# A change to a kernel

A Trainium2 kernel in raw Bass. Each change is traced through the code before it is run; then its result is given, and at the end why.

## The inputs

From the reference program:

~~~python
D_MODEL = 1024
BATCH = 1
SEQ = 256
DEPTH = 1
DEC_BATCH = 1
DEC_SEQ = 1024
PAST_LEN = 256
GRID_W = 64
EPS = 1e-6
D_HY = 512
HY_SHORT = 3
N_BANDS = 8
FILT_EMB = 1 + 2 * N_BANDS
FILT_HID = 64
DECAY_SLOW = -math.log(1e-2) / 1.5
DECAY_FAST = -math.log(1e-2) / 0.3
D_FN = 512
N_FN_GROUPS = 4
FN_GROUP = D_FN // N_FN_GROUPS
D_RG = 1024
N_RG_BLOCKS = 8
RG_BLOCK = D_RG // N_RG_BLOCKS
RG_CONV = 4
RG_C = 8.0
D_FF = -(-8 * D_MODEL // (3 * 256)) * 256
D_IN = 3 * D_HY + D_FN + 2 * D_RG + 3 * D_MODEL
SPLITS = (3 * D_HY, 3 * D_HY + D_FN, 3 * D_HY + D_FN + D_RG, 3 * D_HY + D_FN + 2 * D_RG)
kernel_name = 'hybrid_hyena_fnet_rglru_prefix_step'
_drawn_inputs = setup_inputs
def setup_inputs(seed: int = 0) -> dict:
    key = jax.random.key(seed)
    ks = iter(jax.random.split(key, 48))
    def nrm(shape, scale):
        return jax.random.normal(next(ks), shape, jnp.float32) * scale
    D = D_MODEL
    lam_u = jax.random.uniform(next(ks), (DEPTH, 2, D_RG), jnp.float32, 0.9, 0.999)
    return {
        'x_prompt': nrm((BATCH, SEQ, D), 1.0),
        'x_sample': nrm((DEC_BATCH, DEC_SEQ, D), 1.0),
        'c': nrm((DEC_BATCH, D), 1.0),
        'state_rglru': nrm((DEC_BATCH, DEPTH, 2, D_RG), 0.5),
        'c_ctx': nrm((D,), 1.0),
        'norm1_g': 1.0 + nrm((DEPTH, D), 0.02),
        'norm2_g': 1.0 + nrm((DEPTH, D), 0.02),
        'w_ada': nrm((DEPTH, D, 6 * D), 0.5 * D ** -0.5),
        'b_ada': nrm((DEPTH, 6 * D), 0.01),
        'w_in': nrm((DEPTH, D, D_IN), D ** -0.5),
        'hy_conv_w': nrm((DEPTH, HY_SHORT, 3 * D_HY), HY_SHORT ** -0.5),
        'hy_conv_b': nrm((DEPTH, 3 * D_HY), 0.01),
        'hy_f_w1': nrm((DEPTH, FILT_EMB, FILT_HID), FILT_EMB ** -0.5),
        'hy_f_b1': nrm((DEPTH, FILT_HID), 0.1),
        'hy_f_w2': nrm((DEPTH, FILT_HID, FILT_HID), FILT_HID ** -0.5),
        'hy_f_b2': nrm((DEPTH, FILT_HID), 0.1),
        'hy_f_w3': nrm((DEPTH, FILT_HID, 4 * D_HY), FILT_HID ** -0.5),
        'hy_f_freq': 1.0 + nrm((DEPTH, FILT_HID), 0.1),
        'hy_bias': nrm((DEPTH, 2, D_HY), 0.1),
        'w_a': nrm((DEPTH, D_HY, D), D_HY ** -0.5),
        'w_b': nrm((DEPTH, D_FN, D), D_FN ** -0.5),
        'rg_conv_w': nrm((DEPTH, RG_CONV, D_RG), RG_CONV ** -0.5),
        'rg_conv_b': nrm((DEPTH, D_RG), 0.01),
        'rg_wr': nrm((DEPTH, 2, N_RG_BLOCKS, RG_BLOCK, RG_BLOCK), RG_BLOCK ** -0.5),
        'rg_br': nrm((DEPTH, 2, D_RG), 0.01),
        'rg_wi': nrm((DEPTH, 2, N_RG_BLOCKS, RG_BLOCK, RG_BLOCK), RG_BLOCK ** -0.5),
        'rg_bi': nrm((DEPTH, 2, D_RG), 0.01),
        'rg_lam': jnp.log(lam_u) - jnp.log1p(-lam_u),
        'w_c': nrm((DEPTH, D_RG, D), D_RG ** -0.5),
        'w_o': nrm((DEPTH, D, D), D ** -0.5),
        'w_gu': nrm((DEPTH, D, 2 * D_FF), D ** -0.5),
        'w_down': nrm((DEPTH, D_FF, D), D_FF ** -0.5),
        'final_g': 1.0 + nrm((D,), 0.02),
    }
def setup_inputs(seed=0):
    import zlib
    import numpy as np
    out = dict(_drawn_inputs(seed))
    spreads = {}
    factors = {'state_rglru': 8.0,
     'norm1_g': 3.687,
     'norm2_g': 8.0,
     'rg_br': 29.325,
     'rg_bi': 26.166,
     'final_g': 7.554,
     'rg_conv_b': 6.258}
    for name, (base, spread) in spreads.items():
        noise = np.random.default_rng([zlib.crc32(name.encode()), seed]).standard_normal(out[name].shape)
        drawn = base * np.exp(spread * noise) if base else spread * noise
        out[name] = __import__('jax').numpy.asarray(drawn.astype(out[name].dtype))
    for name, factor in factors.items():
        out[name] = (out[name] * factor).astype(out[name].dtype)
    return out
~~~

## The kernel

This version passes the check below. Parts that the changes do not touch are left out, as marked.

~~~python
import math
from contextlib import ExitStack
import numpy as np
import concourse.bass as bass
from concourse import mybir
F32 = mybir.dt.float32
F32R = mybir.dt.float32r
ALU = mybir.AluOpType
ACT = mybir.ActivationFunctionType
AX_X = mybir.AxisListType.X
P = 128
D = 1024
KD = D // P
LAT, CTX = 1024, 256
T = LAT + CTX
NL, NC = LAT // P, CTX // P
NT = NL + NC
PIECES = [(0, 512, 0), (512, 1024, 0), (1024, 1280, 1)]
SEQS = [(0, LAT, 0), (LAT, T, 1)]
D_HY = 512
CH = D_HY // P
# ... lines 22 to 24 left out
RG_C = 8.0
FILT_EMB, FILT_HID = 17, 64
FH = 9 + 3
# ... lines 28 to 30 left out
ROWS_FIRST = ADA_FIRST // 2
QUAD, QUADS = 32, 4
FIRST_MIX = 3
MIX_BANKS = 5
V_N1, V_N2, V_FG, V_BADA = 0, KD, 2 * KD, 3 * KD
V_HY = V_BADA + 48
V_LAM = V_HY + 64
V_HB = V_LAM + 2 * KD
V_SEL = V_HB + 8
V_ALL = V_SEL + 2
R_CONV, R_CONVB, R_BR, R_BI, R_ST = 512, 516, 517, 519, 521
R_ALL = 523
TILES_L1, TILES_L2, TILES_L3 = 16, 16, 24
TILES_A, TILES_C, TILES_O = 4, 8, 8
L2_TILE0 = TILES_L1
# ... lines 46 to 51 stand in the diff
TWO_PI = [6.28125, 0.0019353071795864769]
ROUND = 1.5 * 2.0 ** 23
PI_BELOW = 3.1415925
SCRATCH = [("hy_s", (16, P, T)), ("k_s", (8, P, 2 * FH * P)), ("gate_s", (24, P, T)), ("za_s", (CH, P, T)),
# ... lines 56 to 133 left out
        for out, terms, first in ((w[i], terms_w, None), (x[i], terms_x, temp(12 + s))):
            sums.append((out, [(a, c) for a, c in terms if abs(c) > 1e-9], first))
    for k in range(4):
        for out, terms, first in sums:
# ... lines 138 to 151 left out
        self.eng, self.sem, self.n = eng, sem, 0
# ... lines 153 to 197 left out
def places(buf, width, first=0):
# ... lines 199 to 214 left out
        part = 0 if "re" in name else 1
# ... lines 216 to 228 left out
def build_program(nc, dr):
    ctx = ExitStack()
    with ctx:
        def sem(name):
            return ctx.enter_context(nc.semaphore(name))
        def sb(stack, name, shape, dt=F32):
            return stack.enter_context(nc.sbuf_tensor(name, shape, dt))
# ... lines 236 to 238 left out
        st = ExitStack()
# ... lines 240 to 244 left out
        h_hi = sb(ctx, "h_hi", [P, KD, T], F32R)
        h_lo = sb(ctx, "h_lo", [P, KD, T], F32R)
        vec = sb(ctx, "vec", [P, V_ALL])
        mod = sb(ctx, "mod", [P, 48, 2])
        norm_a = sb(ctx, "norm_a", [P, KD, 2])
        fin = sb(ctx, "fin", [P, KD, 2])
        ones = sb(ctx, "ones", [P, P])
        eps = sb(ctx, "eps", [P, 1])
# ... lines 253 to 256 left out
        sp_w = sb(ctx, "sp_w", [P, 6, 2 * KD])
        sp_pos = sb(ctx, "sp_pos", [P, 2 * KD])
        sp_neg = sb(ctx, "sp_neg", [P, 2 * KD])
        cvec = sb(ctx, "cvec", [P, KD, 2])
        csilu = sb(ctx, "csilu", [P, KD, QUAD])
        banks = ctx.enter_context(nc.psum_tensor("ps", [P, 8 * 512], F32))
        ps = [banks[:, 512 * b:512 * b + 512] for b in range(8)]
# ... lines 264 to 271 left out
        st = ExitStack()
        x_in = sb(st, "x_in", [P, KD, T])
        x_sq_sum = sb(st, "x_sq_sum", [P, T])
        x_sq = [sb(st, f"x_sq{s}", [P, T]) for s in range(2)]
        f_bias = sb(st, "f_bias", [P, 2])
        u_t = [sb(st, f"u_t{s}", [P, 512]) for s in range(2)]
        rstd_col = sb(st, "rstd_col", [P, 2 * NT])
# ... lines 279 to 283 left out
        st = ExitStack()
# ... lines 285 to 295 left out
        st = ExitStack()
# ... lines 297 to 306 left out
        st = ExitStack()
# ... lines 308 to 315 left out
        st = ExitStack()
# ... lines 317 to 328 left out
        st.close()
        low_stack = ExitStack()
        z2_hi = sb(low_stack, "z2_hi", [P, 4, T], F32R)
        z2_lo = sb(low_stack, "z2_lo", [P, 4, T], F32R)
# ... lines 333 to 340 stand in the diff
            return side[k % 2][:, a:e]
        st = ExitStack()
        act_hi = sb(st, "act_hi", [P, 2, T], F32R)
        act_lo = sb(st, "act_lo", [P, 2, T], F32R)
        st.close()
        low_stack.close()
# ... lines 347 to 352 stand in the diff
        sq_end = sil
        sq_end_sum = [w_raw[0][:, 0:512], w_raw[0][:, 512:1024], w_raw[1][:, 0:256]]
        vec_in, consts_in, cvec_in = sem("vec_in"), sem("consts_in"), sem("cvec_in")
# ... lines 356 to 364 left out
        side_in = [sem(f"side_in{s}") for s in range(2)]
# ... lines 366 to 370 left out
        split_done = sem("split_done")
        proj_done = [sem(f"proj_done{b}") for b in range(3)]
        proj_free = [sem(f"proj_free{b}") for b in range(3)]
        mix_done = [sem(f"mix_done{b}") for b in range(MIX_BANKS)]
        mix_free = [sem(f"mix_free{b}") for b in range(MIX_BANKS)]
# ... lines 376 to 383 left out
        sp_ready = sem("sp_ready")
        sp_e, sp_l = sem("sp_e"), sem("sp_l")
        sq_ready = sem("sq_ready")
        x_sq_summed = sem("x_sq_summed")
# ... lines 388 to 393 stand in the diff
        ss_ready = sem("ss_ready")
# ... lines 395 to 403 left out
        z_ready = sem("z_ready")
# ... lines 405 to 410 stand in the diff
        f_free = [sem(f"f_free{b}") for b in range(8)]
# ... lines 412 to 415 left out
        FILT_UNIT = (0, 1, 2, 4, 5, 6)
        SQUARES_UNIT = 3
        ROW_UNIT = tuple(range(7, 7 + 2 * ROWS_FIRST, 2))
        TURN_UNIT = tuple(range(8, 8 + 2 * ROWS_FIRST, 2))
        u_setup = MixUnits([0] * MIX_BANKS, 6 + 1 + 2 * ROWS_FIRST)
# ... lines 421 to 426 left out
        out_base = u3.after(CH)
        NORM_BANKS = (1, 2, 3)
        def mix(b):
            return ps[FIRST_MIX + b]
# ... lines 431 to 440 left out
        def _(sp):
            def load_tile(t, slot):
                sp.dma_start(w_raw[slot][:], stream[t]).then_inc(raw_in[slot], 16)
            def load_ahead(t, slot):
                sp.wait_ge(split_done, t + 1)
                load_tile(t + 2, slot)
# ... lines 447 to 528 left out
            def l3_pass(c, last):
                t = 6 * c + L3_TILE0
                for order in range(2):
# ... lines 532 to 537 left out
                    for g in range(3):
# ... lines 539 to 543 left out
                        sp.dma_start(dr["gate_s"][6 * c + j], g_st[:]).then_inc(gate_stored, 16)
# ... lines 545 to 550 left out
            with sp.Fori(0, CH - 1) as c:
                l3_pass(c, False)
            l3_pass(CH - 1, True)
            load_z(3, dr["zb_s"][3])
# ... lines 555 to 561 stand in the diff
                    sp.wait_ge(side_used, n - 9)
                sp.dma_start(side[n % 2][:], src).then_inc(side_in[n % 2], 16)
# ... lines 564 to 570 stand in the diff
                if n % 2:
                    load_ahead(OUT_TILE0 + (n - 5) // 2, (n - 5) // 2 % 2)
            for n in range(12, 16):
                load_z(n, z_src[n])
            for n in range(8):
                load_side(8 + n, gate_src[8 + n])
                load_ahead(OUT_TILE0 + 4 + n, n % 2)
            for n in range(8):
# ... lines 579 to 587 stand in the diff
            for p, (a, e, _) in enumerate(PIECES):
                sp.wait_ge(y_out, KD * (p + 1))
                sp.dma_start(dr["y"][:, :, a:e], x1[:, :, a:e]).then_inc(y_stored, 16)
# ... lines 591 to 593 left out
        def _(pool):
            nc.gpsimd.memset(csilu[:, :, 2:QUAD], 0.0).then_inc(csilu_set, 1)
            nc.gpsimd.memset(ones[:], 1.0).then_inc(consts_set, 1)
            nc.gpsimd.memset(eps[:], EPS).then_inc(consts_set, 1)
# ... lines 598 to 601 left out
            def split(t, slot, hi, lo):
                pool.wait_ge(raw_in[slot % 2], t * 8 + (16 - 8 * (slot % 2)))
                nc.gpsimd.tensor_tensor(hi[:], w_raw[slot % 2][:], zero_col[:].to_broadcast([P, D]),
                                        ALU.add).then_inc(pool_step, 1)
                pool.wait_ge(pool_step, t + 1)
                nc.gpsimd.tensor_tensor(lo[:], w_raw[slot % 2][:], hi[:].bitcast(F32),
                                        ALU.subtract).then_inc(split_done, 1)
            split(0, 0, w_hi[0], w_lo[0])
            split(1, 1, w_hi[1], w_lo[1])
            with pool.Fori(1, OUT_TILE0 // 2 + 1) as m:
# ... lines 612 to 625 stand in the diff
                         (f_done[7], 6 * s), (f_done[7], 6 * s)]
                for q in range(FFN_TILES):
                    pool.wait_ge(*frees[q])
                    split(FFN_TILES * s + (MIX_TILES + q), q, wf_hi[q], wf_lo[q])
        @block.tensor
        def _(pe):
            mm = nc.tensor.matmul
            def split_product(out, w_pair, x_pair, first, last):
                mm(out, w_pair[0], x_pair[0], start=first, stop=False)
                mm(out, w_pair[0], x_pair[1], start=False, stop=False)
                return mm(out, w_pair[1], x_pair[0], start=False, stop=last)
# ... lines 637 to 651 left out
            def mix_unit(units, it, j):
                b = units.bank(j)
                pe.wait_ge(mix_free[b], units.nth(it, j))
                return mix(b), mix_done[b]
# ... lines 656 to 664 left out
            def ada_turn_unit(units, it, j, rows, at, width):
                out, done = mix_unit(units, it, j)
                pe.wait_ge(ada_row_ready, rows)
                for q in range(width // P):
                    ins = mm(out[:, 2 * q:2 * q + 2], ada_row[:, at + q * P:at + (q + 1) * P],
                             vec[:, V_SEL:V_SEL + 2], start=True, stop=True)
                ins.then_inc(done, 1)
            pe.wait_ge(filt1_in, 32)
            for j, (a, e, _) in enumerate(PIECES):
                out, done = mix_unit(u_setup, 0, FILT_UNIT[j])
                mm(out[0:FILT_HID, 0:e - a], f_w1[:, :], feats[:, a:e], start=True, stop=True).then_inc(done, 1)
            pe.wait_ge(consts_set, 3)
            pe.wait_ge(filt_in, 32)
            pe.wait_ge(sin_ready, 1)
# ... lines 679 to 696 stand in the diff
                           rstd_diag[:, a // P:e // P, :].rearrange("p t m -> p (t m)"),
                           start=True, stop=True).then_inc(proj_done[b], 1)
            def fwd_unit(units, it, j, qs, imag, a_buf, mats):
                out, done = mix_unit(units, it, j)
                for s, q in enumerate(qs):
# ... lines 702 to 842 left out
            def wide_tile(t, use, slot):
                pe.wait_ge(split_done, t + 1)
                projection(use, [(w_hi[slot], w_lo[slot])] * KD, h_pairs,
                           [slice(k * P, k * P + P) for k in range(KD)])
            pe.wait_ge(z_split, 4)
            narrow_tiles(OUT_TILE0, use0)
            pe.wait_ge(z_split, 12)
            with pe.Fori(0, 4) as m:
                for s in range(2):
# ... lines 852 to 870 stand in the diff
                            q = 2 * j + up
                            if p == 0:
                                pe.wait_ge(split_done, FFN_TILES * s + (MIX_TILES + q + 1))
                            n = 2 * (2 * p + j) + up
                            pe.wait_ge(f_free[n % 4], 3 * s + (n // 4 + 1))
                            for k in range(KD):
                                if j == 0 and up == 0:
                                    pe.wait_ge(h2_ready, KD * p + k + 1)
                                ins = split_product(ps[n % 4][:, 0:e - a],
# ... lines 880 to 885 stand in the diff
                    for m in range(KD):
# ... lines 887 to 889 left out
                        for j in range(2):
                            ins = split_product(ps[b][:, 0:e - a],
# ... lines 892 to 897 stand in the diff
                mm(ps[p][:, 0:e - a], ones[:], sq_end_sum[p], start=True, stop=True).then_inc(ms3_ready, 1)
        @block.scalar
        def _(act):
            own = Chain(act, act_step)
            fn = nc.scalar.activation
            def take_mix(units, it, j):
                b = units.bank(j)
                act.wait_ge(mix_done[b], units.nth(it, j) + 1)
                return mix(b), mix_free[b]
            def mix_taken(units, it, j):
                act.wait_ge(mix_free[units.bank(j)], units.nth(it, j) + 1)
# ... lines 909 to 913 left out
            def take_filter(layer):
# ... lines 915 to 918 left out
                for j, (a, e, _) in enumerate(PIECES):
                    src, free = take_mix(u_setup, 0, FILT_UNIT[3 * layer + j])
                    fn(arg[0:rows, a:e], src[0:rows, 0:e - a], ACT.Identity, bias=f_bias[0:rows, layer:layer + 1],
                       scale=f_vec[0:rows, 2:3]).then_inc(free, 1)
            for k in range(KD):
                act.wait_ge(x_loaded[k], 16)
                if k >= 3:
                    act.wait_ge(x_sq_summed, k - 2)
# ... lines 927 to 941 stand in the diff
                own(fn(ada_row[:, :], src[:, :], ACT.Copy))
# ... lines 943 to 948 stand in the diff
                a, e, seq = PIECES[p]
                for k in range(KD):
                    act.wait_ge(made, KD * p + k + 1)
                    fn(h_hi[:, k, a:e], u_at(k, a, e), ACT.Identity,
                       bias=mod[:, shift_chunk + k, seq:seq + 1]).then_inc(rounded, 1)
            act.wait_ge(norm_ready, 1)
# ... lines 955 to 970 stand in the diff
                act.wait_ge(proj_done[0], tile + 2)
                act.wait_ge(proj_done[1], tile + 2)
                fn(hout[s][:, 0:LAT], banks[:, 0:LAT], ACT.Identity, bias=vec[:, bass.ds(4 * tile + (V_HY + 3), 1)],
                   scale=vec[:, bass.ds(4 * tile + (V_HY + 1), 1)]).then_inc(hy_base, 1)
                act.wait_ge(vec_in, 16)
                act.wait_ge(proj_done[2], tile + 2)
                fn(hout[s][:, LAT:T], ps[2][:, 0:CTX], ACT.Identity, bias=vec[:, bass.ds(4 * tile + (V_HY + 3), 1)],
                   scale=vec[:, bass.ds(4 * tile + (V_HY + 1), 1)]).then_inc(hy_base, 1)
# ... lines 979 to 1107 left out
            for n in range(16):
                raw, loaded, count, _ = raw_z(n)
                act.wait_ge(loaded, count)
                if n == 12:
                    for b in range(3):
                        act.wait_ge(proj_done[b], use0 + 8)
                dst = h_hi[:, n - 4, :] if 4 <= n < 12 else z2_hi[:, n % 12, :]
                fn(dst, raw[:], ACT.Copy).then_inc(zhi_ready, 1)
            for b in range(3):
                act.wait_ge(proj_done[b], use0 + 16)
# ... lines 1118 to 1142 stand in the diff
                        act.wait_ge(f_done[b], 3 * s + (2 * n // 4 + 1))
                        if n >= 2 or not first:
                            pb, puse = up_bank((n - 2) % 6)
                            act.wait_ge(f_free[pb], 3 * s + (puse + 2 - (3 if n < 2 else 0)))
                        fn(sil[n % 2][:, 0:e - a], ps[b][:, 0:e - a], ACT.Silu).then_inc(f_free[b], 1)
                    if n >= 1:
                        q = n - 1
                        pb, puse = up_bank(q)
                        act.wait_ge(f_free[pb], 3 * s + (puse + 2))
                        a, e, _ = PIECES[q // 2]
                        if not first:
                            v = KD * (q // 2) + KD - 1
                            act.wait_ge(f_done[4 + v % 4], 6 * s + (v // 4 + 1 - 6))
                        fn(act_hi[:, q % 2, a:e], a32[q % 2][:, 0:e - a], ACT.Copy).then_inc(ahi_ready, 1)
# ... lines 1157 to 1175 left out
        def _(dve):
# ... lines 1177 to 1179 left out
            def take_mix(units, it, j):
                b = units.bank(j)
                dve.wait_ge(mix_done[b], units.nth(it, j) + 1)
                return mix(b), mix_free[b]
# ... lines 1184 to 1190 left out
            def sum_square(k):
                dve.wait_ge(sq_ready, k + 1)
                if k >= 2:
                    dve.wait_ge(x_sq_summed, k - 1)
                tt(x_sq_sum[:], x_sq_sum[:], x_sq[k % 2][:], ALU.add).then_inc(x_sq_summed, 1)
            def reduce_angle(layer):
                rows = P if layer else FILT_HID
                for j in range(3):
                    mix_taken(u_setup, 0, FILT_UNIT[3 * layer + j])
                x, n = arg[0:rows, :], turns[0:rows, :]
                own(ts(n, x, 1.0 / (2 * math.pi), ROUND, ALU.mult, ALU.add))
                own(ts(n, n, ROUND, None, ALU.subtract))
# ... lines 1203 to 1212 stand in the diff
            dve.wait_ge(ident_in, 16)
            tt(rstd_diag[:, :, :], ident[:, :].unsqueeze(1).to_broadcast([P, NT, P]),
               rstd_col[:, :].rearrange("p (t s) -> p t s", s=2)[:, :, 0:1].to_broadcast([P, NT, P]),
               ALU.mult).then_inc(diag_ready, 1)
            def ada_add(units, it, j, group, n):
                src, free = take_mix(units, it, j)
                tt(mod[:, bass.ds(2 * group, n), :], src[:, 0:2 * n].rearrange("p (a b) -> p a b", a=n),
                   vec[:, bass.ds(2 * group + V_BADA, n)].unsqueeze(2).to_broadcast([P, n, 2]),
# ... lines 1221 to 1254 stand in the diff
                    own.settle()
                    dve.sem_inc(proj_free[0], 1)
            def norm_scale(gain, scale_chunk):
                for s in range(2):
                    own(stt(norm_a[:, :, s], mod[:, scale_chunk:scale_chunk + KD, s], 1.0,
                            vec[:, gain:gain + KD], ALU.add, ALU.mult))
            def norm_piece(p, x, root, u_at, shift_chunk, made, rounded, ready):
                a, e, seq = PIECES[p]
                for k in range(KD + 1):
                    if k < KD:
                        if KD * p + k >= 2:
                            dve.wait_ge(ready, KD * p + k - 1)
                        stt(u_at(k, a, e), x[:, k, a:e], norm_a[:, k, seq:seq + 1], root, ALU.mult,
                            ALU.mult).then_inc(made, 1)
                    if k:
                        dve.wait_ge(rounded, KD * p + k)
                        stt(h_lo[:, k - 1, a:e], u_at(k - 1, a, e), mod[:, shift_chunk + k - 1, seq:seq + 1],
                            h_hi[:, k - 1, a:e].bitcast(F32), ALU.add, ALU.subtract).then_inc(ready, 1)
            norm_scale(V_N1, KD)
            dve.sem_inc(norm_ready, 1)
            for p, (a, e, seq) in enumerate(PIECES):
                for k in range(KD + 1):
                    n = KD * p + k
# ... lines 1278 to 1284 stand in the diff
                            if k == 0:
                                dve.wait_ge(proj_done[p], 1)
                            stt(u_t[n % 2][:, 0:e - a], x_in[:, k, a:e], norm_a[:, k, seq:seq + 1], ps[p][:, 0:e - a],
                                ALU.mult, ALU.mult).then_inc(u_ready, 1)
                            if k == KD - 1:
                                dve.wait_ge(u_ready, n + 1)
# ... lines 1291 to 1296 stand in the diff
                               ALU.subtract).then_inc(h_ready, 1)
                        else:
# ... lines 1299 to 1305 stand in the diff
                left = vec[:, bass.ds(4 * tile + V_HY, 1)]
                right = vec[:, bass.ds(4 * tile + (V_HY + 2), 1)]
                dve.wait_ge(hy_base, 2 * tile + 2)
                own.add(stt(h[:, 1:LAT], banks[:, 0:LAT - 1], left, h[:, 1:LAT], ALU.mult, ALU.add))
# ... lines 1310 to 1314 left out
                for b in range(3):
                    dve.sem_inc(proj_free[b], 1)
# ... lines 1317 to 1520 left out
            for m in range(KD):
                if m == 0:
                    dve.wait_ge(side_used, KD)
                take_branch(16 + m, m)
# ... lines 1525 to 1557 stand in the diff
                ub, un = (2 * n + 1) % 4, (2 * n + 1) // 4
# ... lines 1559 to 1564 left out
            def gated_remainder(s, n):
                a, e, _ = PIECES[n // 2]
                dve.wait_ge(ahi_ready, 6 * s + (n + 1))
                tt(act_lo[:, n % 2, a:e], a32[n % 2][:, 0:e - a], act_hi[:, n % 2, a:e].bitcast(F32),
                   ALU.subtract).then_inc(act_ready, 1)
            def add_square_end(p, k):
# ... lines 1571 to 1573 left out
                a, e, _ = PIECES[p]
                tt(sq_end_sum[p], sq_end_sum[p], sq_end[k % 2][:, 0:e - a], ALU.add).then_inc(sq3_summed, 1)
# ... lines 1576 to 1582 stand in the diff
                        gated_remainder(s, n - 1)
                dve.wait_ge(act_ready, 6 * s + 6)
                for p, (a, e, seq) in enumerate(PIECES):
                    for m in range(KD):
                        v = KD * p + m
                        b = 4 + v % 4
                        dve.wait_ge(f_done[b], 6 * s + (v // 4 + 1))
                        stt(x1[:, m, a:e], ps[b][:, 0:e - a], mod[:, 5 * KD + m, seq:seq + 1], x1[:, m, a:e],
                            ALU.mult, ALU.add).then_inc(f_free[b], 1)
                        if last and m >= 2:
                            add_square_end(p, m - 1)
                    if last:
                        add_square_end(p, KD - 1)
# ... lines 1596 to 1669 left out
    lam = np.asarray(rg_lam)[0].reshape(2, KD, P).transpose(2, 1, 0).reshape(P, 16)
# ... lines 1671 to 1673 left out
    vec = np.concatenate([columns(np.asarray(norm1_g)[0]), columns(np.asarray(norm2_g)[0]),
                          columns(np.asarray(final_g)), columns(np.asarray(b_ada)[0]), hy, lam,
                          np.asarray(hy_bias)[0].reshape(8, P).T, sel], axis=1)
# ... lines 1677 to 1706 left out
    dr = {k: nc.dram_tensor(f"in_{k}", v.shape, F32, kind="ExternalInput").ap() for k, v in arrays.items()}
    for name, shape in (("y", (P, KD, T)), ("state_out", (P, KD, 2))):
        dr[name] = nc.dram_tensor(f"out_{name}", shape, F32, kind="ExternalOutput").ap()
    for name, shape in SCRATCH:
        dr[name] = nc.dram_tensor(f"scratch_{name}", shape, F32).ap()
# ... lines 1712 to 1716 left out
~~~

## The check

Each version is built for the chip and then run in the instruction-level simulator with its race detector on. The run must end, and the outputs must be finite and agree with the reference within bounds. A version can fail by a data race, a semaphore race, a deadlock, NaN or inf, wrong values, a read of memory that it has not written, or a refusal by the build. The simulator fills memory that was never written with NaN and refuses most reads of bytes that still belong to an earlier tile. The race detector takes semaphore waits and drains, with what follows from them, as order. Queue order serves between TensorE's matmuls and transposes, except in the row-tile case below; on another engine it does not order a compute instruction's write after an earlier compute instruction's read, whatever the distance. It also counts as data races, when nothing orders them, two engines on one PSUM bank and 32-partition quadrant, reads included; two matmuls from different row tiles of one tiling mode into one bank and quadrant; and two Pool instructions in which different Q7 cores both read or both write the same 16 partitions, the cores being counted from each operand's start partition. A wait on an engine's compute instruction covers its earlier compute instructions. Most reads of SBUF or PSUM bytes last written under another tensor's name are refused, padding included.

## Change 1, to the kernel above

~~~diff
--- before.py
+++ after.py
@@ -46,6 +46,9 @@
 L3_TILE0 = L2_TILE0 + TILES_L2
 OUT_TILE0 = L3_TILE0 + TILES_L3
 MIX_TILES = OUT_TILE0 + 2 * TILES_A + TILES_C + TILES_O
+OUT_BANKS = 4
+OUT_ORDER = [list(range(KD)), list(range(KD)), list(range(1, KD)) + [0]]
+NORM_AT = [{2: (0,), 3: (1, 2), 4: (3, 4), 5: (5, 6), 6: (7, 8)}, {2: (0,), 4: (1,), 6: (2,), KD: (3, 4, 5, 6, 7, 8)}]
 FFN_STEPS = FF // 2
 FFN_TILES = 6
 N_TILES = MIX_TILES + FFN_STEPS * FFN_TILES
@@ -333,8 +336,10 @@
         x1 = sb(low_stack, "x1", [P, KD, T])
         st = ExitStack()
         side = [sb(st, f"side{s}", [P, T]) for s in range(2)]
-        sb(st, "under_g_st", [P, 1664])
+        wo_first = [sb(st, "wo_first0", [P, D], F32R)]
+        sb(st, "under_g_st", [P, 1664 - D])
         zraw = [sb(st, f"zraw{s}", [P, T]) for s in range(2)]
+        wo_first.append(sb(st, "wo_first1", [P, D], F32R))
         st.close()
         sq_o, sq_sum = zraw
         def norm2_u(k, a, e):
@@ -347,6 +352,11 @@
         st = ExitStack()
         wf_hi = list(w_hi) + [sb(st, f"wf_hi{s}", [P, D], F32R) for s in range(2, 6)]
         wf_lo = list(w_lo) + [sb(st, f"wf_lo{s}", [P, D], F32R) for s in range(2, 6)]
+        last = ExitStack()
+        wo_last = [sb(last, f"wo_last{s}", [P, D], F32R) for s in range(2)]
+        last.close()
+        wo_hi = [wo_first[0]] + wf_hi + [wo_last[0]]
+        wo_lo = [wo_first[1]] + wf_lo + [wo_last[1]]
         sil = [sb(st, f"sil{s}", [P, 512]) for s in range(2)]
         a32 = [sb(st, f"a32_{s}", [P, 512]) for s in range(2)]
         st.close()
@@ -388,6 +398,7 @@
         rms_ready, diag_ready, norm_ready = sem("rms_ready"), sem("diag_ready"), sem("norm_ready")
         f_bias_set = sem("f_bias_set")
         u_ready, hi_ready, h_ready = sem("u_ready"), sem("hi_ready"), sem("h_ready")
+        u_act = sem("u_act")
         rin_zero = sem("rin_zero")
         hy_base, hy_conved = sem("hy_base"), sem("hy_conved")
         taps_ready, taps_sq = sem("taps_ready"), sem("taps_sq")
@@ -405,6 +416,9 @@
         zhi_ready, z_split = sem("zhi_ready"), sem("z_split")
         side_used = sem("side_used")
         mhi_ready, m_split = sem("mhi_ready"), sem("m_split")
+        x_again = [sem(f"x_again{m}") for m in range(KD)]
+        o_done = [sem(f"o_done{b}") for b in range(OUT_BANKS)]
+        o_free = [sem(f"o_free{b}") for b in range(OUT_BANKS)]
         sq1_ready, sq_summed = sem("sq1_ready"), sem("sq_summed")
         u2_ready, h2_hi, h2_ready = sem("u2_ready"), sem("h2_hi"), sem("h2_ready")
         f_done = [sem(f"f_done{b}") for b in range(8)]
@@ -555,7 +569,7 @@
             sp.wait_ge(za_stored, 16 * (1 + CH))
             sp.wait_ge(gate_stored, 16 * (1 + TILES_L3))
             def load_side(n, src):
-                if 2 <= n < 10 or n >= 26:
+                if 2 <= n < 10:
                     for b in range(3):
                         sp.wait_ge(proj_free[b], OUT_TILE0 + n)
                 elif n >= 10:
@@ -564,7 +578,7 @@
             z_src = [dr["zb_s"][c] for c in range(4)] + [dr["zc_s"][n] for n in range(8)] + \
                     [dr["za_s"][c] for c in range(4)]
             gate_src = [dr["gate_s"][8 + m] for m in range(8)] + [dr["gate_s"][16 + m] for m in range(8)] + \
-                       [dr["gate_s"][m] for m in range(8)] + [dr["x"][m] for m in range(8)]
+                       [dr["gate_s"][m] for m in range(8)]
             for n in range(4, 12):
                 load_z(n, z_src[n])
                 load_side(n - 4, gate_src[n - 4])
@@ -579,9 +593,10 @@
                 load_side(16 + n, gate_src[16 + n])
                 if n % 2:
                     load_ahead(OUT_TILE0 + 12 + n // 2, n // 2 % 2)
-            for n in range(8):
-                load_side(24 + n, gate_src[24 + n])
-                load_ahead(OUT_TILE0 + 16 + n, n % 2)
+            for m in range(KD):
+                sp.wait_ge(m_split, m + 1)
+                sp.dma_start(x1[:, m, :], dr["x"][m]).then_inc(x_again[m], 16)
+                load_ahead(OUT_TILE0 + 16 + m, m % 2)
             with sp.Fori(0, FFN_STEPS * FFN_TILES // 2 - 1) as m:
                 load_ahead(2 * m + MIX_TILES, 0)
                 load_ahead(2 * m + (MIX_TILES + 1), 1)
@@ -612,14 +627,18 @@
                 for s in range(2):
                     pool.wait_ge(proj_done[2], 2 * m + s)
                     split(2 * m + s, s, w_hi[s], w_lo[s])
-            chunks = [2] * TILES_A + [1] * TILES_C + [2] * TILES_A + [1] * TILES_O
+            chunks = [2] * TILES_A + [1] * TILES_C + [2] * TILES_A
             for n in range(2, len(chunks)):
                 t = OUT_TILE0 + n
                 pool.wait_ge(proj_done[2], OUT_TILE0 + 1 + sum(chunks[:n - 1]))
                 split(t, n % 2, w_hi[n % 2], w_lo[n % 2])
+            for m in range(TILES_O):
+                if m in (1, 2):
+                    pool.wait_ge(proj_done[2], OUT_TILE0 + 1 + sum(chunks[:len(chunks) - 2 + m]))
+                split(OUT_TILE0 + len(chunks) + m, m, wo_hi[m], wo_lo[m])
             for q in range(FFN_TILES):
-                if q < 2:
-                    pool.wait_ge(proj_done[2], OUT_TILE0 + 1 + 31 + q)
+                v = 2 * KD + OUT_ORDER[2].index(q + 1)
+                pool.wait_ge(o_done[v % OUT_BANKS], v // OUT_BANKS + 1)
                 split(MIX_TILES + q, q, wf_hi[q], wf_lo[q])
             with pool.Fori(1, FFN_STEPS) as s:
                 frees = [(f_done[0], 3 * s), (f_done[1], 3 * s), (f_done[2], 3 * s), (f_done[3], 3 * s),
@@ -679,18 +698,19 @@
             for j, (a, e, _) in enumerate(PIECES):
                 out, done = mix_unit(u_setup, 0, FILT_UNIT[3 + j])
                 mm(out[:, 0:e - a], f_w2[:, :], h1f[:, a:e], start=True, stop=True).then_inc(done, 1)
-            out, done = mix_unit(u_setup, 0, SQUARES_UNIT)
-            pe.wait_ge(x_sq_summed, KD - 1)
-            for tile in range(NT):
-                ins = mm(out[:, 2 * tile:2 * tile + 2], x_sq_sum[:, tile * P:(tile + 1) * P], ones[:, 0:2],
-                         start=True, stop=True)
-            ins.then_inc(done, 1)
             pe.wait_ge(csilu_set, 2)
             pe.wait_ge(vec_in, 16)
             for r in range(ROWS_FIRST):
                 ada_row_unit(u_setup, 0, ROW_UNIT[r], [2 * r, 2 * r + 1], 16)
+                if r == 0:
+                    out, done = mix_unit(u_setup, 0, SQUARES_UNIT)
+                    pe.wait_ge(x_sq_summed, KD - 1)
+                    for tile in range(NT):
+                        ins = mm(out[:, 2 * tile:2 * tile + 2], x_sq_sum[:, tile * P:(tile + 1) * P], ones[:, 0:2],
+                                 start=True, stop=True)
+                    ins.then_inc(done, 1)
                 ada_turn_unit(u_setup, 0, TURN_UNIT[r], r + 1, 0, 512)
-                if r == 0:
+                if r == 1:
                     pe.wait_ge(diag_ready, 1)
                     for b, (a, e, _) in enumerate(PIECES):
                         mm(ps[b][:, 0:e - a], ones[:],
@@ -852,19 +872,37 @@
                     wide_tile(2 * m + (OUT_TILE0 + 4 + s), 2 * m + (use0 + 8 + s), s)
             pe.wait_ge(z_split, 16)
             narrow_tiles(OUT_TILE0 + 12, use0 + 16)
-            pe.wait_ge(m_split, KD)
-            for m in range(KD):
-                wide_tile(OUT_TILE0 + 16 + m, use0 + 24 + m, m % 2)
-            for p, (a, e, _) in enumerate(PIECES):
+            def norm2_sum(p):
+                a, e, _ = PIECES[p]
                 b = NORM_BANKS[p]
                 pe.wait_ge(mix_free[b], out_base[b])
-                pe.wait_ge(sq_summed, 3 * (KD - 2) + p + 1)
+                pe.wait_ge(sq_summed, (KD - 1) * (p + 1))
                 mm(mix(b)[:, 0:e - a], ones[:], sq_sum[:, a:e], start=True, stop=True).then_inc(mix_done[b], 1)
-            for b in range(3):
-                pe.wait_ge(proj_free[b], use0 + 32)
-            for b in (0, 4):
-                pe.wait_ge(mix_free[b], out_base[b])
-            with pe.Fori(0, FFN_STEPS) as s:
+            for p, (a, e, _) in enumerate(PIECES):
+                for i, m in enumerate(OUT_ORDER[p]):
+                    v = KD * p + i
+                    b = v % OUT_BANKS
+                    if p == 0:
+                        pe.wait_ge(split_done, OUT_TILE0 + 16 + m + 1)
+                    if v < 3:
+                        pe.wait_ge(proj_free[v], use0 + 24)
+                    elif v == 3:
+                        pe.wait_ge(mix_free[0], out_base[0])
+                    else:
+                        pe.wait_ge(o_free[b], v // OUT_BANKS)
+                    for k in range(KD):
+                        if v == 0:
+                            pe.wait_ge(m_split, k + 1)
+                        ins = split_product(ps[b][:, 0:e - a],
+                                            [w[m][:, k * P:(k + 1) * P] for w in (wo_hi, wo_lo)],
+                                            [h_hi[:, k, a:e], h_lo[:, k, a:e]], k == 0, k == KD - 1)
+                    ins.then_inc(o_done[b], 1)
+                    if p and i == 1:
+                        norm2_sum(p - 1)
+            for b in range(OUT_BANKS):
+                pe.wait_ge(o_free[b], 3 * KD // OUT_BANKS)
+            pe.wait_ge(mix_free[4], out_base[4])
+            def ffn_step(s, first=False):
                 for p, (a, e, _) in enumerate(PIECES):
                     for j in range(2):
                         for up in range(2):
@@ -880,6 +918,8 @@
                                                     [wf_hi[q][:, k * P:(k + 1) * P], wf_lo[q][:, k * P:(k + 1) * P]],
                                                     [h_hi[:, k, a:e], h_lo[:, k, a:e]], k == 0, k == KD - 1)
                             ins.then_inc(f_done[n % 4], 1)
+                            if first and n == 0:
+                                norm2_sum(2)
                 pe.wait_ge(split_done, FFN_TILES * s + (MIX_TILES + FFN_TILES))
                 for p, (a, e, _) in enumerate(PIECES):
                     pe.wait_ge(act_ready, 6 * s + (2 * p + 2))
@@ -892,6 +932,9 @@
                                                 [w[4 + j][:, m * P:(m + 1) * P] for w in (wf_hi, wf_lo)],
                                                 [act_hi[:, j, a:e], act_lo[:, j, a:e]], j == 0, j == 1)
                         ins.then_inc(f_done[b], 1)
+            ffn_step(0, first=True)
+            with pe.Fori(1, FFN_STEPS) as s:
+                ffn_step(s)
             for p, (a, e, _) in enumerate(PIECES):
                 pe.wait_ge(f_free[p], 1 + 3 * FFN_STEPS)
                 pe.wait_ge(sq3_summed, (KD - 1) * (p + 1))
@@ -927,15 +970,16 @@
                 fn((x_sq[k % 2] if k else x_sq_sum)[:], x_in[:, k, :], ACT.Square).then_inc(sq_ready, 1)
                 if k == 1:
                     take_filter(0)
+                if k == 3:
+                    act.wait_ge(sp_ready, 1)
+                    fn(sp_w[:, 2, :], sp_w[:, 1, :], ACT.Exp).then_inc(sp_e, 1)
+                    act.wait_ge(sp_ready, 2)
+                    fn(sp_w[:, 4, :], sp_w[:, 3, :], ACT.Ln).then_inc(sp_l, 1)
                 if k == KD - 3:
                     act.wait_ge(arg_ready, 1)
                     fn(h1f[:, :], arg[0:FILT_HID, :], ACT.Sin).then_inc(sin_ready, 1)
             take_filter(1)
             act.wait_ge(consts_set, 3)
-            src, free = take_mix(u_setup, 0, SQUARES_UNIT)
-            own(fn(rstd_col[:, :], src[:, 0:2 * NT], ACT.Sqrt, bias=eps[:, 0:1], scale=1.0 / D))
-            act.sem_inc(free, 1)
-            act.sem_inc(rms_ready, 1)
             for r in range(ROWS_FIRST):
                 src, free = take_mix(u_setup, 0, ROW_UNIT[r])
                 act.wait_ge(mod_ready, r)
@@ -943,6 +987,11 @@
                 act.sem_inc(free, 1)
                 act.sem_inc(ada_row_ready, 1)
                 if r == 0:
+                    src, free = take_mix(u_setup, 0, SQUARES_UNIT)
+                    own(fn(rstd_col[:, :], src[:, 0:2 * NT], ACT.Sqrt, bias=eps[:, 0:1], scale=1.0 / D))
+                    act.sem_inc(free, 1)
+                    act.sem_inc(rms_ready, 1)
+                if r == 1:
                     act.wait_ge(arg_ready, 2)
                     fn(h2f[:, :], arg[:, :], ACT.Sin).then_inc(sin_ready, 1)
             def round_normed(p, u_at, shift_chunk, made, rounded):
@@ -955,16 +1004,17 @@
             for p, (a, e, seq) in enumerate(PIECES):
                 for k in range(KD):
                     if p == 0:
+                        if k % 2:
+                            if k >= 2:
+                                act.wait_ge(h_ready, k - 1)
+                            fn(u_t[k % 2][:, 0:e - a], x_in[:, k, a:e], ACT.Identity, bias=mod[:, k, seq:seq + 1],
+                               scale=norm_a[:, k, seq:seq + 1]).then_inc(u_act, 1)
                         fn(h_hi[:, k, a:e], x_in[:, k, a:e], ACT.Identity, bias=mod[:, k, seq:seq + 1],
                            scale=norm_a[:, k, seq:seq + 1]).then_inc(hi_ready, 1)
                     else:
                         act.wait_ge(u_ready, KD * p + k + 1)
                         fn(h_hi[:, k, a:e], u_t[(KD * p + k) % 2][:, 0:e - a], ACT.Identity,
                            bias=mod[:, k, seq:seq + 1]).then_inc(hi_ready, 1)
-            act.wait_ge(sp_ready, 1)
-            fn(sp_w[:, 2, :], sp_w[:, 1, :], ACT.Exp).then_inc(sp_e, 1)
-            act.wait_ge(sp_ready, 2)
-            fn(sp_w[:, 4, :], sp_w[:, 3, :], ACT.Ln).then_inc(sp_l, 1)
             own.restart()
             def conv_base(tile, s):
                 act.wait_ge(hy_stored[s], 8 * tile + (16 - 8 * s))
@@ -1118,25 +1168,40 @@
             for m in range(KD):
                 act.wait_ge(side_used, KD + m + 1)
                 fn(h_hi[:, m, :], x1[:, m, :], ACT.Copy).then_inc(mhi_ready, 1)
-            for k in range(KD):
-                for b, (a, e, _) in enumerate(PIECES):
-                    act.wait_ge(proj_free[b], use0 + 24 + k + 1)
-                    if k >= 2:
-                        act.wait_ge(sq_summed, 3 * (k - 2) + b + 1)
-                    fn((sq_o if k else sq_sum)[:, a:e], x1[:, k, a:e], ACT.Square).then_inc(sq1_ready, 1)
-            for p, (a, e, _) in enumerate(PIECES):
+            def norm2_root(p):
+                a, e, _ = PIECES[p]
                 b = NORM_BANKS[p]
                 act.wait_ge(mix_done[b], out_base[b] + 1)
                 fn(mix(b)[:, 0:e - a], mix(b)[:, 0:e - a], ACT.Sqrt, bias=eps[:, 0:1],
                    scale=1.0 / D).then_inc(mix_free[b], 1)
-            for p in range(2):
-                round_normed(p, norm2_u, 3 * KD, u2_ready, h2_hi)
+            def norm2_round(p, k):
+                a, e, seq = PIECES[p]
+                act.wait_ge(u2_ready, KD * p + k + 1)
+                fn(h_hi[:, k, a:e], norm2_u(k, a, e), ACT.Identity,
+                   bias=mod[:, 3 * KD + k, seq:seq + 1]).then_inc(h2_hi, 1)
+            for p, (a, e, _) in enumerate(PIECES):
+                for i in range(KD + 1):
+                    if i < KD:
+                        v = KD * p + i
+                        act.wait_ge(o_free[v % OUT_BANKS], v // OUT_BANKS + 1)
+                        if i >= 2:
+                            act.wait_ge(sq_summed, (KD - 1) * p + i - 1)
+                        fn((sq_o if i else sq_sum)[:, a:e], x1[:, OUT_ORDER[p][i], a:e],
+                           ACT.Square).then_inc(sq1_ready, 1)
+                    if p:
+                        if i == 2:
+                            norm2_root(p - 1)
+                        for k in NORM_AT[p - 1].get(i, ()):
+                            if k < KD:
+                                norm2_round(p - 1, k)
+            norm2_root(2)
             def up_bank(n):
                 return (2 * n + 1) % 4, (2 * n + 1) // 4
             def ffn_step(s, first):
                 for n in range(7):
                     if first and n == 2:
-                        round_normed(2, norm2_u, 3 * KD, u2_ready, h2_hi)
+                        for k in range(KD):
+                            norm2_round(2, k)
                     if n < 6:
                         a, e, _ = PIECES[n // 2]
                         b = 2 * n % 4
@@ -1203,10 +1268,39 @@
                 for part in TWO_PI:
                     own(stt(x, n, -part, x, ALU.mult, ALU.add))
                 ts(x, x, PI_BELOW, -PI_BELOW, ALU.min, ALU.max).then_inc(arg_ready, 1)
+            def softplus(part):
+                w = [sp_w[:, n, :] for n in range(6)]
+                if part == 0:
+                    dve.wait_ge(vec_in, 16)
+                    lam = vec[:, V_LAM:V_LAM + 16]
+                    own(ts(w[0], lam, -1.0, None, ALU.mult))
+                    own(tt(w[1], lam, w[0], ALU.min))
+                    own(ts(w[0], w[0], 0.0, None, ALU.max))
+                    dve.sem_inc(sp_ready, 1)
+                if part == 1:
+                    dve.wait_ge(sp_e, 1)
+                    own(ts(w[3], w[2], 1.0, None, ALU.add))
+                    dve.sem_inc(sp_ready, 1)
+                    own(ts(w[5], w[3], 1.0, None, ALU.subtract))
+                    own(ts(sp_pos[:], w[5], 0.0, None, ALU.is_equal))
+                    own(tt(w[5], w[5], sp_pos[:], ALU.add))
+                    own(nc.vector.reciprocal(w[5], w[5]))
+                if part == 2:
+                    dve.wait_ge(sp_l, 1)
+                    own(tt(w[4], w[4], sp_pos[:], ALU.add))
+                    own(tt(w[4], w[4], w[5], ALU.mult))
+                    own(tt(w[4], w[4], w[2], ALU.mult))
+                    own(tt(w[4], w[4], w[0], ALU.add))
+                    own(ts(sp_pos[:], w[4], RG_C, None, ALU.mult))
+                    own(ts(sp_neg[:], w[4], -RG_C, None, ALU.mult))
             sum_square(1)
+            softplus(0)
             reduce_angle(0)
+            softplus(1)
             for k in range(2, KD):
                 sum_square(k)
+                if k == 4:
+                    softplus(2)
             reduce_angle(1)
             dve.wait_ge(rms_ready, 1)
             own(nc.vector.reciprocal(rstd_col[:, :], rstd_col[:, :]))
@@ -1221,34 +1315,12 @@
                    ALU.add).then_inc(free, 1)
                 dve.wait_ge(free, units.nth(it, j) + 1)
                 dve.sem_inc(mod_ready, 1)
-            def softplus():
-                dve.wait_ge(vec_in, 16)
-                lam = vec[:, V_LAM:V_LAM + 16]
-                w = [sp_w[:, n, :] for n in range(6)]
-                own(ts(w[0], lam, -1.0, None, ALU.mult))
-                own(tt(w[1], lam, w[0], ALU.min))
-                own(ts(w[0], w[0], 0.0, None, ALU.max))
-                dve.sem_inc(sp_ready, 1)
-                dve.wait_ge(sp_e, 1)
-                own(ts(w[3], w[2], 1.0, None, ALU.add))
-                dve.sem_inc(sp_ready, 1)
-                own(ts(w[5], w[3], 1.0, None, ALU.subtract))
-                own(ts(sp_pos[:], w[5], 0.0, None, ALU.is_equal))
-                own(tt(w[5], w[5], sp_pos[:], ALU.add))
-                own(nc.vector.reciprocal(w[5], w[5]))
-                dve.wait_ge(sp_l, 1)
-                own(tt(w[4], w[4], sp_pos[:], ALU.add))
-                own(tt(w[4], w[4], w[5], ALU.mult))
-                own(tt(w[4], w[4], w[2], ALU.mult))
-                own(tt(w[4], w[4], w[0], ALU.add))
-                own(ts(sp_pos[:], w[4], RG_C, None, ALU.mult))
-                own(ts(sp_neg[:], w[4], -RG_C, None, ALU.mult))
             dve.wait_ge(vec_in, 16)
             for r in range(ROWS_FIRST):
                 ada_add(u_setup, 0, TURN_UNIT[r], 2 * r, 4)
-                if r == 0:
+                if r == 1:
                     dve.wait_ge(proj_done[0], 1)
-                for k in ((0, 1, 2), (3, 4, 5), (6, 7), ())[r]:
+                for k in ((), (0, 1, 2, 3), (4, 5, 6, 7), ())[r]:
                     dve.wait_ge(x_loaded[k], 16)
                     own.add(tt(x_in[:, k, 0:512], x_in[:, k, 0:512], ps[0], ALU.mult))
                 if r == 2:
@@ -1278,7 +1350,9 @@
                     if k < KD:
                         if n >= 2:
                             dve.wait_ge(h_ready, n - 1)
-                        if p == 0:
+                        if p == 0 and k % 2:
+                            dve.sem_inc(u_ready, 1)
+                        elif p == 0:
                             ts(u_t[n % 2][:, 0:e - a], x_in[:, k, a:e], norm_a[:, k, seq:seq + 1],
                                mod[:, k, seq:seq + 1], ALU.mult, ALU.add).then_inc(u_ready, 1)
                         else:
@@ -1291,6 +1365,8 @@
                                 dve.sem_inc(proj_free[p], 1)
                     if k:
                         dve.wait_ge(u_ready, n)
+                        if p == 0:
+                            dve.wait_ge(u_act, k // 2)
                         dve.wait_ge(hi_ready, n)
                         if p == 0:
                             tt(h_lo[:, k - 1, a:e], u_t[(n - 1) % 2][:, 0:e - a], h_hi[:, k - 1, a:e].bitcast(F32),
@@ -1299,7 +1375,6 @@
                             stt(h_lo[:, k - 1, a:e], u_t[(n - 1) % 2][:, 0:e - a], mod[:, k - 1, seq:seq + 1],
                                 h_hi[:, k - 1, a:e].bitcast(F32), ALU.add, ALU.subtract).then_inc(h_ready, 1)
             dve.wait_ge(h_ready, 3 * KD)
-            softplus()
             own.restart()
             def conv_sides(tile, s):
                 h = hout[s]
@@ -1525,33 +1600,48 @@
                 if m:
                     split_merged(m - 1)
             split_merged(KD - 1)
-            dve.wait_ge(m_split, KD)
-            def add_square(k, b):
-                a, e, _ = PIECES[b]
-                dve.wait_ge(sq1_ready, 3 * k + b + 1)
-                if k >= 2:
-                    dve.wait_ge(sq_summed, 3 * (k - 2) + b + 1)
+            norm_scale(V_N2, 4 * KD)
+            def add_square(p, i):
+                a, e, _ = PIECES[p]
+                dve.wait_ge(sq1_ready, KD * p + i + 1)
+                if i >= 2:
+                    dve.wait_ge(sq_summed, (KD - 1) * p + i - 1)
                 tt(sq_sum[:, a:e], sq_sum[:, a:e], sq_o[:, a:e], ALU.add).then_inc(sq_summed, 1)
-            for m in range(KD):
-                job = 24 + m
-                dve.wait_ge(side_in[job % 2], 16 * (job // 2 + 1))
-                for b, (a, e, seq) in enumerate(PIECES):
-                    dve.wait_ge(proj_done[b], use0 + job + 1)
-                    stt(x1[:, m, a:e], ps[b][:, 0:e - a], mod[:, 2 * KD + m, seq:seq + 1], side[job % 2][:, a:e],
-                        ALU.mult, ALU.add).then_inc(proj_free[b], 1)
-                    if m >= 2:
-                        add_square(m - 1, b)
-            for b in range(3):
-                add_square(KD - 1, b)
-            norm_scale(V_N2, 4 * KD)
-            def norm2_piece(p):
+            def norm2_root(p):
                 a, e, _ = PIECES[p]
                 b = NORM_BANKS[p]
                 dve.wait_ge(mix_free[b], out_base[b] + 1)
                 own(nc.vector.reciprocal(mix(b)[:, 0:e - a], mix(b)[:, 0:e - a]))
-                norm_piece(p, x1, mix(b)[:, 0:e - a], norm2_u, 3 * KD, u2_ready, h2_hi, h2_ready)
-            norm2_piece(0)
-            norm2_piece(1)
+            def norm2_part(p, k):
+                a, e, seq = PIECES[p]
+                if k < KD:
+                    if KD * p + k >= 2:
+                        dve.wait_ge(h2_ready, KD * p + k - 1)
+                    stt(norm2_u(k, a, e), x1[:, k, a:e], norm_a[:, k, seq:seq + 1],
+                        mix(NORM_BANKS[p])[:, 0:e - a], ALU.mult, ALU.mult).then_inc(u2_ready, 1)
+                if k:
+                    dve.wait_ge(h2_hi, KD * p + k)
+                    stt(h_lo[:, k - 1, a:e], norm2_u(k - 1, a, e), mod[:, 3 * KD + k - 1, seq:seq + 1],
+                        h_hi[:, k - 1, a:e].bitcast(F32), ALU.add, ALU.subtract).then_inc(h2_ready, 1)
+            for p, (a, e, seq) in enumerate(PIECES):
+                for i in range(KD + 1):
+                    if i < KD:
+                        m = OUT_ORDER[p][i]
+                        v = KD * p + i
+                        b = v % OUT_BANKS
+                        dve.wait_ge(x_again[m], 16)
+                        dve.wait_ge(o_done[b], v // OUT_BANKS + 1)
+                        stt(x1[:, m, a:e], ps[b][:, 0:e - a], mod[:, 2 * KD + m, seq:seq + 1], x1[:, m, a:e],
+                            ALU.mult, ALU.add).then_inc(o_free[b], 1)
+                        if i >= 2:
+                            add_square(p, i - 1)
+                        if i == KD - 1:
+                            add_square(p, i)
+                    if p:
+                        if i == 2:
+                            norm2_root(p - 1)
+                        for k in NORM_AT[p - 1].get(i, ()):
+                            norm2_part(p - 1, k)
             def gated_unit(s, n):
                 a, e, _ = PIECES[n // 2]
                 gb, gn = 2 * n % 4, 2 * n // 4
@@ -1576,7 +1666,9 @@
             def ffn_step(s, first=False, last=False):
                 for n in range(7):
                     if first and n == 2:
-                        norm2_piece(2)
+                        norm2_root(2)
+                        for k in range(KD + 1):
+                            norm2_part(2, k)
                     if n < 6:
                         gated_unit(s, n)
                     if n:
~~~

### Trace

1. The hunks, in order.
- `OUT_BANKS`, `OUT_ORDER`, `NORM_AT`: the output projection runs piece by piece over `ps[0..3]`.
- New SBUF names `wo_first0/1`, `wo_last0/1`; `wo_hi[1..6]` are `wf_hi[0..5]`.
- New semaphores `u_act`, `x_again[8]`, `o_done[4]`, `o_free[4]`.
- SP: x is reloaded into `x1[:, m, :]` after `m_split`, no longer into `side`.
- Pool: eight `w_o` splits; FFN splits wait on `o_done`.
- PE: the squares unit moves behind row unit 0, the diagonal matmul to r = 1; new output loop; `norm2_sum(2)` inside FFN step 0.
- ACT: Exp and Ln at k = 3, Sqrt at r = 0, Sin at r = 1; odd k of piece 0 writes `u_t[1]`; squares, roots and rounds interleaved.
- DVE: `softplus` in three parts; `sem_inc(u_ready)` for odd k; new output loop; `wait_ge(m_split, KD)` removed.

2. Layout, in floats per partition. From the start of the low stack, `z2_hi` and `z2_lo` fill 0..10240. The eight `wf` tiles 2..5 take 0..8192 and `wo_last` takes 8192..10240, the same bytes as `sil` and `a32`. Above `x1`: `side` 0..2560, `wo_first0` 2560..3584, `zraw` 4224..6784 as before, `wo_first1` 6784..7808. Growth is at most 4 KiB; the total and the earlier owners of the `wo_first` bytes are in lines left out.

3. Can a `w_o` split overwrite bytes that PE still reads? `chunks` has 16 entries and sums to 24. m = 1 writes `w_hi[0]`, last used by tile 14, and waits for `sum(chunks[:15])` = 22, which includes tile 14. m = 2 waits for 24, every narrow tile, so m = 3..7 over `z2` come after the last reader too. `OUT_TILE0` = 56 is even, so the slot m % 2 matches `raw_in`. FFN tile q overwrites `wo_hi[q+1]`: q = 0 gives v = 16 and `o_done[0]` ≥ 5; q = 5 gives v = 21 and `o_done[1]` ≥ 6, each the last matmul group on that weight. `sil` over `wo_last` is written after `f_done`, later in PE order than v = 22. These waits hold.

4. Reload of x. `sp.wait_ge(m_split, m + 1)` precedes the DMA into `x1[:, m, :]`; the body of `split_merged` is left out. DVE reads only after `x_again[m]` ≥ 16, one semaphore per DMA. Weight tile 23 of the output phase is loaded at m = 5, behind `m_split` ≥ 6, and the printed merge lines do not depend on any `w_o` split. The removed `wait_ge(m_split, KD)` is replaced, for the `x1` write, by `x_again`.

5. Output loop banks. v = 0..2 wait for `proj_free` ≥ `use0 + 24`; the old code gave `use0 + job + 1`, so job 23 yields that value. v = 3 uses `ps[3]` = `mix(0)` behind `mix_free[0]`. v = 4 waits `o_free[0]` ≥ 1, v = 23 waits `o_free[3]` ≥ 5, and the closing wait is 6 per bank, matching 24 / 4 increments. Roots live in `ps[4..6]`, apart from these. The down projection writes `ps[6]` only after PE has waited for `h2_ready` ≥ 24.

6. Does the second norm form a cycle? Piece p = 1, i = 2: ACT's square waits `sq_summed` ≥ 8, which DVE gives by `add_square(1, 1)` right after its `stt`. ACT's root needs `norm2_sum(0)`, which needs `sq_summed` ≥ 7, reached at the end of p = 0. At i = 3 DVE part 2 waits `h2_hi` ≥ 2; ACT rounds k = 1 after square 3, whose `add_square(1, 2)` DVE has already issued. At p = 2, i = 8, parts 3..8 alternate with rounds 3..7 up to `h2_ready` = 16. `norm2_root(2)` on ACT needs PE's unit n = 0, which needs `h2_ready` ≥ 8 and FFN tile 0, both earlier. No cycle appears.

7. Setup order. `MixUnits.bank` is left out. PE issues row 7, squares, turn 8; ACT copies row 0, then takes the Sqrt, so the two orders agree. DVE runs `sum_square(1)`, `softplus(0)`, `reduce_angle(0)`, `softplus(1)`. ACT's square k = 3 needs `x_sq_summed` ≥ 1, given; Exp needs `sp_ready` ≥ 1, given; the second `sp_ready` increment follows `wait_ge(sp_e, 1)`. Square k = 4 needs `sum_square(2)`, which follows `softplus(1)`. `diag_ready` is raised before the `ada_add` loop, ahead of PE's r = 1. This part advances.

8. First norm, piece 0, ACT side. k = 1 is the first write of `u_t[1]`; k = 3 waits `h_ready` ≥ 2, the remainder that read it. DVE reads it at k = 2 after `u_act` ≥ 1 and at k = 8 after `u_act` ≥ 4. Those pairs are ordered.

9. First norm, piece 0, DVE side, by hand.
- k = 0: `ts(u_t[0], ...).then_inc(u_ready, 1)`, which fires at completion.
- k = 1: `n >= 2` is false, so no wait is issued; `dve.sem_inc(u_ready, 1)` follows at once. Then come `wait_ge(u_ready, 1)`, `wait_ge(u_act, 0)`, `wait_ge(hi_ready, 1)` and the `tt` that reads `u_t[0]`.

Which increment meets `u_ready` ≥ 1? The Trainium skill, "PSUM — Partial Sum Buffer", states that semaphore operations run on the sequencer, which waits only for earlier instructions to be dispatched, not completed. So the `sem_inc` can bring the count to 1 while the `ts` is in flight, and it alone can satisfy the wait. `u_act` ≥ 0 is empty, and `hi_ready` ≥ 1 comes from ACT, which in piece 0 does not wait on `u_ready`. The Trainium skill, "VectorE: DVE Perf Modes", warns that a same-engine read after write is not made safe by the pipeline drain. The wait can pass without the `ts`, and the read of `u_t[0]` loses its only order.

10. Later trips. k = 2: `ts`, then `wait_ge(u_ready, 2)` needs both earlier increments. k = 3: `wait_ge(h_ready, 2)` names the `tt` issued after the k = 2 `ts`, and a wait on a compute instruction covers earlier compute instructions of that engine, so the `sem_inc` comes after the third increment. k = 5 and k = 7 behave alike through `h_ready` ≥ 4 and ≥ 6. Only k = 1 is exposed.

11. Weighing. Steps 3 to 8 close on printed waits. Step 9 does not: two unordered increments of `u_ready` stand before `wait_ge(u_ready, 1)`, and it lies in the first norm, before all the output-phase changes. The unordered read of `u_t[0]` is a consequence and comes after that wait in the queue, so a data race ranks second. A refusal for space or semaphore count cannot be formed from the printed lines. The forecast is a semaphore race on `u_ready` at p = 0, k = 1.

Verdict before the run: it fails with a semaphore race (chance of passing: 14 in 100).

### Result

The version failed with a data race.

~~~text
RaceCondition: Single-core race (core 0)
READ(u_t0) without proper synchronization with prior op WRITE(u_t0) which is DVE instruction #49, but this READ is only synchronized with DVE instructions through #48.
Prior Instruction I-6287 : DVE TensorScalarPtr out=[dt.float32@u_t0_set:[[512, 128], [1, 512]]] in=[dt.float32@x_in_set:[[10240, 128], [1, 512]], dt.float32@norm_a_set:[[16, 128], [1, 1]], dt.float32@mod_set:[[96, 128], [1, 1]]] op0=AluOpType.mult reverse0=False op1=AluOpType.add reverse1=False apply_transpose=False is_tensor_scalar_addr=False is_scalar_tensor_tensor=False is_tensor_tensor_scan=False negate_second_output=False  update:S[u_ready]++1
Current Instruction I-6292 : DVE TensorTensor wait:S[hi_ready]>=1 out=[dt.float32r@h_lo_set:[[10240, 128], [1, 512]]] in=[dt.float32@u_t0_set:[[512, 128], [1, 512]], dt.float32@h_hi_set:[[10240, 128], [1, 512]]] op=AluOpType.subtract  update:S[h_ready]++1
~~~

## Trying a fix

Step 9 found it: I-6287, DVE #49, is the k = 0 `ts` on `u_t0`; I-6292 is the k = 1 `tt`, ordered only through #48. The bare `sem_inc` must follow the `ts` completion, so it needs `u_ready` ≥ n first; odd k = 3, 5, 7 share the guard.

~~~diff
--- before.py
+++ after.py
@@ -1352,4 +1352,5 @@
                             dve.wait_ge(h_ready, n - 1)
                         if p == 0 and k % 2:
+                            dve.wait_ge(u_ready, n)
                             dve.sem_inc(u_ready, 1)
                         elif p == 0:
~~~

At k = 1 the new wait can be met only by the `ts` of k = 0, and the increment comes after it, so the `tt` reads a finished `u_t[0]`. At odd k exactly n increments are already issued, so nothing deadlocks, and all later counts stay as they were. No space or semaphore is added. The remaining risk is a later fault that the early stop hid, chiefly in the output loop or the left-out owners of the `wo_first` bytes. Chance of passing: 77 in 100.

The patched version passed the check.

The pass confirms that waiting for `u_ready` ≥ n before the bare `sem_inc` removes the reported race, and that nothing the early stop hid fails the check; the patched version was not run on a chip. It is a cure: the wait for the same count now also stands ahead of the increment, and the later wait stays. No part of the change is given up. At k = 3, 5 and 7 the `h_ready` wait already gave that order, so the guard adds none there.

## Why change 1 failed

As step 9 says, semaphore operations run on the sequencer, which does not wait for earlier instructions to complete; that rule decides the case. Before the change every increment of `u_ready` rode on a `ts` or an `stt`, so the same wait meant completion.

A chip may be exposed too: the skill's "VectorE: DVE Perf Modes" reports stale same-engine reads where no semaphore and no other DVE operation intervenes, and here no wait before the read needs the `ts` to finish. The failing version was not run on a chip.

The trace in hindsight. Step 9 reached the cause, down to "the read of `u_t[0]` loses its only order". Step 11 ranked the outcomes wrongly: "a data race ranks second". It took the place of the wait in the queue as deciding which report comes first, and did not check that.

The detector takes a wait, with what follows from the increments that meet it, as order. The bare `sem_inc` needs no completion and carries no order from the `ts`, so a data race at the read could be forecast from step 9 itself. For a wait for at least a count, an increment that the wait did not count can race when it is ordered neither after the wait nor after the increments that the wait counted. The increment of the `ts` has neither order in the failing version, yet the `sem_inc` ahead of the wait on DVE meets it alone, so the semaphore race that the trace named is no hazard there. The run stopped with the data race.

In the patched version the `ts` increment is counted before the `sem_inc` is issued, so the hazard at k = 1 is gone. The counts in steps 3 to 8 and 10 recount as written, and the patch leaves the lines of steps 3 to 7 unchanged.

To carry over. When a change replaces an instruction's `then_inc` by a bare `sem_inc` to keep a count aligned, check on every trip, and first on those where a guard leaves out another wait, whether that increment can meet a wait meant for an earlier instruction still in flight. If it can, follow it to the read that the wait guarded, since the fault showed here as a data race on that buffer.
